# A change to a kernel

A Trainium2 kernel in Tile for eight cores. Each change is traced through the code before it is run; then its result is given, and at the end why.

## The inputs

From the reference program:

~~~python
D_MODEL = 1024
BATCH = 1
SEQ = 2048
DEPTH = 1
CHUNK = 64
N_META = 16
N_MIXERS = 3
POOL_WINDOWS = (2, 4, 8, 16)
N_POOL_GROUPS = len(POOL_WINDOWS)
POOL_GROUP = D_MODEL // N_POOL_GROUPS
N_HEADS = 8
HEAD_DIM = D_MODEL // N_HEADS
KV_LATENT = D_MODEL // 4
IDX_HEADS = 8
IDX_DIM = 64
TOPK_MAX = 256
Q_BLOCK = 128
CONV_WIDTH = 3
D_FF = -(-8 * D_MODEL // (3 * 256)) * 256
B_PROJ = D_MODEL + KV_LATENT + IDX_HEADS * IDX_DIM + IDX_DIM + IDX_HEADS
ALPHA = (2.0 * DEPTH) ** 0.25
BETA = (8.0 * DEPTH) ** -0.25
LN_EPS = 1e-5
kernel_name = "hybrid_pool_dsa_shortconv_deepnorm_trunk"
_drawn_inputs = setup_float32
def setup_float32(seed: int = 0) -> dict:
    key = jax.random.key(0)
    ks = iter(jax.random.split(key, 32))
    n_a, n_b, n_c = _n_of_kind(0), _n_of_kind(1), _n_of_kind(2)
    def nrm(shape, scale):
        return jax.random.normal(next(ks), shape, jnp.float32) * scale
    def near_one(shape):
        return 1.0 + nrm(shape, 0.02)
    d = D_MODEL
    return {
        "x": nrm((BATCH, SEQ, d), 1.0),
        "meta": nrm((N_META, d), 1.0),
        "a_w_in": nrm((n_a, d, d), d ** -0.5),
        "a_w_group": nrm((n_a, N_POOL_GROUPS, POOL_GROUP, POOL_GROUP), POOL_GROUP ** -0.5),
        "a_scale": near_one((n_a, d)),
        "a_w_out": nrm((n_a, d, d), BETA * d ** -0.5),
        "b_w_in": nrm((n_b, d, B_PROJ), d ** -0.5),
        "b_w_uk": nrm((n_b, N_HEADS, HEAD_DIM, KV_LATENT), HEAD_DIM ** -0.5),
        "b_w_uv": nrm((n_b, N_HEADS, KV_LATENT, HEAD_DIM), KV_LATENT ** -0.5),
        "b_w_out": nrm((n_b, d, d), BETA * d ** -0.5),
        "c_w_in": nrm((n_c, d, 3 * d), d ** -0.5),
        "c_conv": nrm((n_c, CONV_WIDTH, d), CONV_WIDTH ** -0.5),
        "c_w_out": nrm((n_c, d, d), BETA * d ** -0.5),
        "ln_mix_g": near_one((DEPTH, d)),
        "ln_mix_b": nrm((DEPTH, d), 0.02),
        "ffn_w_gu": nrm((DEPTH, d, 2 * D_FF), d ** -0.5),
        "ffn_w_down": nrm((DEPTH, D_FF, d), BETA * D_FF ** -0.5),
        "ln_ffn_g": near_one((DEPTH, d)),
        "ln_ffn_b": nrm((DEPTH, d), 0.02),
    }
def setup_float32(seed=0):
    import zlib
    import numpy as np
    out = dict(_drawn_inputs(seed))
    spreads = {}
    factors = {'meta': 8.0, 'a_scale': 6.832, 'ln_mix_b': 2.743, 'ln_ffn_g': 2.882, 'ln_ffn_b': 2.903}
    for name, (base, spread) in spreads.items():
        noise = np.random.default_rng([zlib.crc32(name.encode()), seed]).standard_normal(out[name].shape)
        drawn = base * np.exp(spread * noise) if base else spread * noise
        out[name] = __import__('jax').numpy.asarray(drawn.astype(out[name].dtype))
    for name, factor in factors.items():
        out[name] = (out[name] * factor).astype(out[name].dtype)
    return out
def setup_inputs():
    return {k: jnp.asarray(v).astype(jnp.bfloat16) for k, v in setup_float32(0).items()}
~~~

## The kernel

This version passes the check below.

~~~python
import concourse.bass as bass
from concourse import mybir
from concourse.libnrt import PhysicalAddress, get_fabric, logical_to_physical_core_id
from concourse.masks import make_identity
F32 = mybir.dt.float32
BF16 = mybir.dt.bfloat16
ACT = mybir.ActivationFunctionType
ALU = mybir.AluOpType
ACTE = mybir.EngineType.Activation
DVE = mybir.EngineType.DVE
PE = mybir.EngineType.PE
POOL = mybir.EngineType.Pool
SP = mybir.EngineType.SP
D = 1024
FF = 2816
NJ = FF // 128
TOK = 256
HALO = 16
W = HALO + TOK
ALPHA = 2.0 ** 0.25
EPS = 1e-5 / ALPHA**2
WINDOWS = (2, 4, 8, 16)
GROUP_ORDER = (3, 2, 1, 0)
JBLOCKS = ((0, 2), (2, 4), (4, 6), (6, 8), (8, 10), (10, 14), (14, 18), (18, 22))
SPLIT_J = 8
CH = 32
NCH = TOK // CH
QC = D // 4
def input_shard_spec():
    return {}
class Peers:
    def __init__(self, arm):
        self.me = arm.logical % 8
        first = arm.logical - self.me
        self.pa = [
            PhysicalAddress.from_phys(logical_to_physical_core_id(first + r, arm.node_id_4), node_id=arm.node_id_4)
            for r in range(8)
        ]
    def mask(self, src, dst):
        a, b = self.pa[src], self.pa[dst]
        return get_fabric().get_dma_mask(a.rid, int(a.se_id), b.rid, int(b.se_id))
    def send(self, cc, dst, pieces, sem):
        to = self.pa[dst]
        cc.remote_dma_fused(
            [
                bass.RemoteDMATransfer(
                    dma_engine_mask=self.mask(self.me, dst),
                    pieces=[
                        ([bass.Src(i)], [bass.Dst(o, rid=to.rid, pnc=to.pnc, write_sem=sem.sem)]) for i, o in pieces
                    ],
                )
            ]
        )
    def gathered(self, ranks):
        return sum(self.mask(r, 0).bit_count() for r in ranks)
def kernel(tc, ins, outs):
    nc = tc.nc
    out = outs[0][0]
    x, meta = ins["x"][0], ins["meta"]
    w_in, w_grp, w_out = ins["a_w_in"][0], ins["a_w_group"][0], ins["a_w_out"][0]
    w_gu, w_dn = ins["ffn_w_gu"][0], ins["ffn_w_down"][0]
    with (
        tc.sbuf_pool(name="keep", bufs=1) as keep,
        tc.psum_pool(name="psA", bufs=4) as psA,
        tc.psum_pool(name="psD", bufs=4) as psD,
        tc.manual_schedule(engines={PE, ACTE, DVE}),
    ):
        gu = keep.tile([128, 8, 2, FF], BF16, name="gu")
        recv = [[keep.tile([128, D], BF16, name=f"recv{c}_{b}") for b in range(2)] for c in range(NCH)]
        h1T = keep.tile([128, 8, TOK], BF16, name="h1T")
        ident = keep.tile([128, 128], BF16, name="ident")
        pair = keep.tile([128, CH], F32, name="pair")
        mask = keep.tile([128, 4, 6], F32, name="mask")
        cols = keep.tile([128, 24], F32, name="cols")
        g2q = keep.tile([128, QC], BF16, name="g2q")
        b2q = keep.tile([128, QC], BF16, name="b2q")
        half_neg = keep.tile([128, 1], F32, name="half_neg")
        eps = keep.tile([128, 1], F32, name="eps")
        n1 = keep.tile([128, 2, D], BF16, name="n1")
        warm = keep.tile([128, 512], BF16, name="warm")
        sc, lncol = cols[:, 0:8], cols[:, 8:24]
        nc.vector.memset(warm[:], 0.0)
        nc.vector.memset(half_neg[:], -0.5)
        nc.vector.memset(eps[:], EPS)
        def warm_up(n):
            for _ in range(n):
                ps = psA.tile([128, 512], F32, name="pa")
                nc.tensor.matmul(ps[:], warm[:, 0:128], warm[:], start=True, stop=True)
        with (
            tc.sbuf_pool(name="stats", bufs=3) as stats,
            tc.collective(replica_groups=[list(range(8))], shared_outs=[r[:] for rs in recv for r in rs], sems=NCH + 1) as cc,
        ):
            with tc.sbuf_pool(name="mix", bufs=1) as mix:
                xn = mix.tile([128, 2, D], BF16, name="xn")
                hal = mix.tile([HALO, D], BF16, name="hal")
                win = mix.tile([128, 8, D], BF16, name="win")
                wg = mix.tile([128, 4, 2, 256], BF16, name="wg")
                wo = mix.tile([128, 8, D], BF16, name="wo")
                xT = mix.tile([128, 8, W], BF16, name="xT")
                vT = mix.tile([128, 8, TOK], BF16, name="vT")
                yT = mix.tile([128, 8, TOK], BF16, name="yT")
                vecs = mix.tile([24, 128], BF16, name="vecs")
                ones = mix.tile([128, 2 * W], BF16, name="ones")
                def load_win(engine, g, k):
                    c = slice(256 * g, 256 * g + 256)
                    engine.dma_start(
                        win[:, k, c], w_in[128 * k.start : 128 * k.stop, c].rearrange("(k p) c -> p k c", p=128)
                    )
                dummy = stats.tile([128, 1], F32, name="dummy")
                nc.scalar.activation(dummy[:], half_neg[:], ACT.Silu)
                load_win(nc.scalar, GROUP_ORDER[0], slice(0, 4))
                for arm in tc.SwitchCoreId([SP]):
                    first = TOK * (arm.logical % 8)
                    own = x[first : first + TOK, :].rearrange("(t p) c -> p t c", t=2)
                    nc.sync.dma_start(xn[:, :, 0:512], own[:, :, 0:512])
                    nc.sync.dma_start(hal[:], x[first - HALO : first, :] if first else meta[:, :])
                    nc.sync.dma_start(xn[:, :, 512:1024], own[:, :, 512:1024])
                load_win(nc.sync, GROUP_ORDER[0], slice(4, 8))
                make_identity(nc, ident[:])
                for g in GROUP_ORDER[1:]:
                    load_win(nc.sync, g, slice(0, 8))
                nc.sync.dma_start(wg[:], w_grp.rearrange("g (k p) e -> p g k e", p=128))
                for i, v in enumerate((ins["a_scale"][0], ins["ln_mix_g"][0], ins["ln_mix_b"][0])):
                    nc.gpsimd.dma_start(vecs[8 * i : 8 * i + 8, :], v.rearrange("(k p) -> k p", p=128))
                for h in (1, 0):
                    nc.sync.dma_start(
                        wo[:, 4 * h : 4 * h + 4, :],
                        w_out[512 * h : 512 * h + 512, :].rearrange("(k p) c -> p k c", p=128),
                    )
                for a, b in JBLOCKS:
                    for s in range(2):
                        nc.sync.dma_start(
                            gu[:, :, s, 128 * a : 128 * b],
                            w_gu[:, FF * s + 128 * a : FF * s + 128 * b].rearrange("(k p) c -> p k c", p=128),
                        )
                for quarter, v in ((g2q, ins["ln_ffn_g"]), (b2q, ins["ln_ffn_b"])):
                    for q in range(4):
                        nc.sync.dma_start(
                            quarter[CH * q : CH * q + CH, :], v[0:1, QC * q : QC * q + QC].broadcast_to([CH, QC])
                        )
                nc.vector.memset(ones[:], 1.0)
                def x_transposed(b):
                    for i in range(4):
                        d = 4 * b + i
                        ps = psA.tile([128, 512], F32, name="pa")
                        for t in range(2):
                            nc.tensor.matmul(
                                ps[:, 128 * t : 128 * t + 128],
                                xn[:, t, 128 * d : 128 * d + 128],
                                ident[:],
                                start=True,
                                stop=True,
                            )
                        if d % 2:
                            nc.vector.tensor_copy(xT[:, d, HALO:W], ps[:, 0:TOK])
                        else:
                            nc.scalar.copy(xT[:, d, HALO:W], ps[:, 0:TOK])
                warm_up(5)
                x_transposed(0)
                ps = psD.tile([128, 512], F32, name="d")
                for d in range(8):
                    nc.tensor.matmul(
                        ps[:, HALO * d : HALO * d + HALO],
                        hal[:, 128 * d : 128 * d + 128],
                        ident[0:HALO, 0:HALO],
                        start=True,
                        stop=True,
                    )
                nc.vector.tensor_copy(xT[:, :, 0:HALO], ps[:, 0 : 8 * HALO].rearrange("p (d t) -> p d t", d=8))
                warm_up(1)
                with tc.sbuf_pool(name="pool_tmp", bufs=2) as tmp:
                    def project(g):
                        u = tmp.tile([128, 2, W], F32, name="u", bufs=4)
                        first = g == GROUP_ORDER[0]
                        ups = [(psD if first else psA).tile([128, 512], F32, name="d" if first else "pa") for c in range(2)]
                        for lo, hi in ((0, 4), (4, 8)) if first else ((0, 8),):
                            for c, ps in enumerate(ups):
                                m = 2 * g + c
                                for k in range(lo, hi):
                                    nc.tensor.matmul(
                                        ps[:, 0:W],
                                        win[:, k, 128 * m : 128 * m + 128],
                                        xT[:, k, :],
                                        start=k == 0,
                                        stop=k == 7,
                                    )
                                if hi == 8:
                                    nc.scalar.copy(u[:, c, :], ps[:, 0:W])
                                elif c == 0:
                                    x_transposed(1)
                        return u
                    def summed(g, u):
                        w = WINDOWS[g]
                        a = tmp.tile([128, 2, W], F32, name="a")
                        b = tmp.tile([128, 2, W], F32, name="b")
                        if w == 4:
                            nc.vector.tensor_tensor(a[:, :, 1:W], u[:, :, 1:W], u[:, :, 0 : W - 1], ALU.add)
                            nc.vector.tensor_tensor(b[:, :, 3:W], a[:, :, 3:W], a[:, :, 1 : W - 2], ALU.add)
                        else:
                            nc.vector.tensor_tensor_scan(
                                a[:].rearrange("p c t -> p (c t)"),
                                ones[:],
                                u[:].rearrange("p c t -> p (c t)"),
                                0.0,
                                ALU.mult,
                                ALU.add,
                            )
                            nc.gpsimd.tensor_tensor(
                                b[:, :, HALO:W], a[:, :, HALO:W], a[:, :, HALO - w : W - w], ALU.subtract
                            )
                        return b
                    def pooled(g, u, b):
                        nc.vector.scalar_tensor_tensor(
                            vT[:, 2 * g : 2 * g + 2, :],
                            b[:, :, HALO:W],
                            1.0 / WINDOWS[g],
                            u[:, :, HALO:W],
                            ALU.mult,
                            ALU.subtract,
                        )
                    def group(g):
                        for e in range(2):
                            m = 2 * g + e
                            ps = psA.tile([128, 512], F32, name="pa")
                            for k in range(2):
                                nc.tensor.matmul(
                                    ps[:, 0:TOK],
                                    wg[:, g, k, 128 * e : 128 * e + 128],
                                    vT[:, 2 * g + k, :],
                                    start=k == 0,
                                    stop=k == 1,
                                )
                            nc.scalar.mul(yT[:, m, :], ps[:, 0:TOK], sc[:, m : m + 1])
                    korder = [2 * g + c for g in GROUP_ORDER for c in range(2)]
                    st1 = [stats.tile([128, 12], F32, name="st1") for t in range(2)]
                    zs = [[psD.tile([128, 512], F32, name="d") for h in range(2)] for t in range(2)]
                    def mixed(t, h, lo, hi):
                        z = zs[t][h]
                        if lo == 0 and t == 0:
                            nc.tensor.matmul(z[:], ident[:], xn[:, t, 512 * h : 512 * h + 512], start=True, stop=False)
                        for i in range(lo, hi):
                            k = korder[i]
                            nc.tensor.matmul(
                                z[:],
                                yT[:, k, 128 * t : 128 * t + 128],
                                wo[:, k, 512 * h : 512 * h + 512],
                                start=i == 0 and t > 0,
                                stop=i == 7,
                            )
                    def measured(t, h):
                        z = zs[t][h]
                        if t:
                            nc.vector.tensor_tensor(z[:], z[:], xn[:, t, 512 * h : 512 * h + 512], ALU.add)
                        nc.vector.bn_stats(st1[t][:, 6 * h : 6 * h + 6], z[:])
                    u3 = project(3)
                    b3 = summed(3, u3)
                    u2 = project(2)
                    b2 = summed(2, u2)
                    pooled(3, u3, b3)
                    u1 = project(1)
                    ps = psA.tile([128, 512], F32, name="pa")
                    nc.tensor.matmul(ps[:, 0:24], vecs[:], ident[0:24, 0:24], start=True, stop=True)
                    nc.vector.tensor_scalar(sc[:, 0:2], ps[:, 0:2], 0.5 / ALPHA, None, ALU.mult)
                    nc.vector.tensor_scalar(sc[:, 2:8], ps[:, 2:8], 1.0 / ALPHA, None, ALU.mult)
                    nc.vector.tensor_copy(lncol, ps[:, 8:24])
                    b1 = summed(1, u1)
                    pooled(2, u2, b2)
                    pooled(1, u1, b1)
                    u0 = project(0)
                    nc.vector.tensor_tensor(
                        vT[:, 0:2, :], u0[:, :, HALO - 1 : W - 1], u0[:, :, HALO:W], ALU.subtract
                    )
                    group(3)
                    group(2)
                    group(1)
                    mixed(0, 0, 0, 4)
                    group(0)
                    mixed(0, 1, 0, 4)
                    mixed(0, 0, 4, 8)
                    measured(0, 0)
                    mixed(0, 1, 4, 8)
                    measured(0, 1)
                def deviation(t):
                    mv = stats.tile([128, 2], F32, name="mv")
                    nc.vector.bn_aggr(mv[:], st1[t][:])
                    ve = stats.tile([128, 1], F32, name="ve")
                    rstd = stats.tile([128, 1], F32, name="rstd")
                    nc.vector.tensor_scalar(ve[:], mv[:, 1:2], EPS, None, ALU.add)
                    nc.gpsimd.tensor_tensor(rstd[:], ve[:], half_neg[:], ALU.pow)
                    return mv[:, 0:1], rstd
                def normed(t, mu, rstd):
                    nb = stats.tile([128, 1], F32, name="nb")
                    nc.vector.scalar_tensor_tensor(nb[:], mu, -1.0, rstd[:], ALU.mult, ALU.mult)
                    nc.scalar.activation(n1[:, t, 0:512], zs[t][0][:], ACT.Identity, bias=nb[:], scale=rstd[:])
                    nc.vector.tensor_scalar(n1[:, t, 512:1024], zs[t][1][:], mu, rstd[:], ALU.subtract, ALU.mult)
                def half(cols, t):
                    return cols.rearrange("p (c i) -> p i c", c=NCH)[:, 16 * t : 16 * t + 16, :]
                def transposed(t):
                    for q in range(2):
                        ps = psA.tile([128, 512], F32, name="pa")
                        for i in range(4):
                            d = 4 * q + i
                            nc.tensor.matmul(
                                ps[:, 128 * i : 128 * i + 128],
                                n1[:, t, 128 * d : 128 * d + 128],
                                ident[:],
                                start=True,
                                stop=True,
                            )
                        for i in range(4):
                            d = 4 * q + i
                            o = half(h1T[:, d, :], t)
                            src = ps[:, 128 * i : 128 * i + 128].rearrange("p (i c) -> p i c", c=NCH)
                            if q:
                                nc.vector.tensor_scalar(
                                    o, src, lncol[:, d : d + 1], lncol[:, 8 + d : 9 + d], ALU.mult, ALU.add
                                )
                            else:
                                nc.scalar.activation(
                                    o, src, ACT.Identity, bias=lncol[:, 8 + d : 9 + d], scale=lncol[:, d : d + 1]
                                )
                normed(0, *deviation(0))
                mixed(1, 0, 0, 8)
                mixed(1, 1, 0, 3)
                transposed(0)
                measured(1, 0)
                mixed(1, 1, 3, 8)
                measured(1, 1)
                stats_b = deviation(1)
            with (
                tc.sbuf_pool(name="ffn", bufs=1, reuse_waits="tile") as ffn,
                tc.sbuf_pool(name="ffn2", bufs=3, reuse_waits="tile") as ffn2,
            ):
                aT = ffn.tile([128, NJ, TOK], BF16, name="aT")
                wd = ffn.tile([128, NJ, D], BF16, name="wd")
                for a, b in JBLOCKS:
                    nc.sync.dma_start(
                        wd[:, a:b, :], w_dn[128 * a : 128 * b, :].rearrange("(k p) c -> p k c", p=128)
                    )
                def gate_up(j, t=None):
                    n = TOK if t is None else 128
                    def take(cols):
                        if t is None:
                            return cols
                        return cols.rearrange("p (c i) -> p c i", c=NCH)[:, :, 16 * t : 16 * t + 16]
                    ps = psA.tile([128, 512], F32, name="pa")
                    for s in range(2):
                        for k in range(8):
                            nc.tensor.matmul(
                                ps[:, n * s : n * s + n],
                                gu[:, k, s, 128 * j : 128 * j + 128],
                                take(h1T[:, k, :]),
                                start=k == 0,
                                stop=k == 7,
                            )
                    sg = ffn2.tile([128, TOK], F32, name="sg")
                    gate, up, act = sg[:, 0:n], ps[:, n : 2 * n], take(aT[:, j, :])
                    nc.scalar.activation(gate, ps[:, 0:n], ACT.Silu)
                    if t is not None:
                        gate, up = (a.rearrange("p (c i) -> p c i", c=NCH) for a in (gate, up))
                    nc.vector.scalar_tensor_tensor(act, up, 1.0 / ALPHA, gate, ALU.mult, ALU.mult)
                for j in range(SPLIT_J):
                    if j == 2:
                        normed(1, *stats_b)
                    if j == SPLIT_J - 3:
                        transposed(1)
                    gate_up(j, 0)
                for j in range(SPLIT_J):
                    gate_up(j, 1)
                for j in range(SPLIT_J, NJ):
                    gate_up(j)
                nc.vector.memset(mask[:], 0.0)
                for b in range(4):
                    nc.vector.memset(mask[CH * b : CH * b + CH, b, :], 1.0)
                for b in range(1, 4):
                    nc.vector.tensor_tensor(
                        pair[:], pair[:] if b > 1 else ident[:, 0:CH], ident[:, CH * b : CH * b + CH], ALU.add
                    )
                nc.scalar.activation(dummy[:], eps[:], ACT.Sqrt)
                rows = out.rearrange("(r i c) d -> c (r i) d", c=NCH, i=CH)
                zc = [None] * NCH
                def down(c, lo, hi):
                    tok = slice(CH * c, CH * c + CH)
                    if lo == 0:
                        zc[c] = psD.tile([128, 512], F32, name="d")
                    z = zc[c]
                    for k in range(lo, hi):
                        for q in range(4):
                            nc.tensor.matmul(
                                z[CH * q : CH * q + CH, 0:QC],
                                aT[:, k, tok],
                                wd[:, k, QC * q : QC * q + QC],
                                start=k == 0,
                                stop=k == NJ - 1,
                            )
                    if lo == 0:
                        for i in range(2):
                            for q in range(4):
                                nc.tensor.matmul(
                                    z[CH * q : CH * q + CH, 128 * i : 128 * i + 128],
                                    h1T[:, 2 * q + i, tok],
                                    ident[:],
                                    start=False,
                                    stop=False,
                                )
                sts = [None] * NCH
                def measured2(c):
                    st = stats.tile([128, 1, 6], F32, name="st")
                    sts[c] = stats.tile([128, 4, 6], F32, name="stq")
                    nc.vector.bn_stats(st[:, 0, :], zc[c][:, 0:QC])
                    nc.vector.tensor_tensor(sts[c][:], mask[:], st[:].broadcast_to([128, 4, 6]), ALU.mult)
                def finish(c):
                    z = zc[c]
                    ps = psA.tile([128, 512], F32, name="pa")
                    for q in range(4):
                        nc.tensor.matmul(
                            ps[CH * q : CH * q + CH, 0:24],
                            pair[:],
                            sts[c][:].rearrange("p b s -> p (b s)"),
                            start=True,
                            stop=True,
                        )
                    mv = stats.tile([128, 2], F32, name="mv2")
                    std = stats.tile([128, 1], F32, name="std")
                    rstd = stats.tile([128, 1], F32, name="rstd2")
                    n2 = ffn2.tile([128, QC], F32, name="n2")
                    nc.vector.bn_aggr(mv[:], ps[:, 0:24])
                    nc.scalar.activation(std[:], mv[:, 1:2], ACT.Sqrt, bias=eps[:])
                    nc.vector.scalar_tensor_tensor(n2[:], z[:, 0:QC], mv[:, 0:1], g2q[:], ALU.subtract, ALU.mult)
                    nc.vector.reciprocal(rstd[:], std[:])
                    mine = ffn2.tile([128, QC], BF16, name="mine")
                    nc.vector.scalar_tensor_tensor(mine[:], n2[:], rstd[:], b2q[:], ALU.mult, ALU.add)
                    for arm in tc.SwitchCoreId([POOL, SP]):
                        p = Peers(arm)
                        last = c == NCH - 1
                        slot = recv[c][p.me // 4][CH * (p.me % 4) : CH * (p.me % 4) + CH, :]
                        pieces = [(mine[CH * q : CH * q + CH, :], slot[:, QC * q : QC * q + QC]) for q in range(4)]
                        if p.me or not last:
                            p.send(cc, 0, pieces, cc.sems[c + (last and p.me > 3)])
                        if p.me == 0:
                            first = CH if last else 0
                            near, far = recv[c][0][first:128, :], recv[c][1][:]
                            if last:
                                for q in range(4):
                                    nc.sync.dma_start(
                                        rows[c, 0:CH, QC * q : QC * q + QC], mine[CH * q : CH * q + CH, :]
                                    )
                                cc.wait_inc(cc.sems[c], p.gathered(range(1, 4)), acquire=[near])
                            else:
                                cc.wait_inc(cc.sems[c], p.gathered(range(8)), acquire=[near, far])
                            nc.sync.dma_start(rows[c, first:128, :], near)
                            if last:
                                cc.wait_inc(cc.sems[c + 1], p.gathered(range(4, 8)), acquire=[far])
                            nc.sync.dma_start(rows[c, 128:256, :], far)
                for c in range(NCH):
                    down(c, 0, 8)
                    if c:
                        finish(c - 1)
                    down(c, 8, NJ)
                    measured2(c)
                finish(NCH - 1)
~~~

## The check

Each version is built for the chip and then run in the instruction-level simulator with its race detector on. The run must end, and the outputs must be finite and agree with the reference within bounds. A version can fail by a data race, a semaphore race, a deadlock, NaN or inf, wrong values, a read of memory that it has not written, or a refusal by the build. The simulator fills memory that was never written with NaN and refuses most reads of bytes that still belong to an earlier tile. Tile gives a tile its slot at its first write; tiles of one tag take their slots in the order in which the code first writes them, while other ready work may be reordered; a deadlock over slots is found when the kernel is built.

## Change 1, to the kernel above

~~~diff
--- before.py
+++ after.py
@@ -72,6 +72,10 @@
         pair = keep.tile([128, CH], F32, name="pair")
         mask = keep.tile([128, 4, 6], F32, name="mask")
         cols = keep.tile([128, 24], F32, name="cols")
+        res = keep.tile([128, NCH - 1, QC], BF16, name="res")
+        g1q = keep.tile([128, QC], BF16, name="g1q")
+        b1q = keep.tile([128, QC], BF16, name="b1q")
+        scratch = tc.dram_tile([TOK, D], BF16, name="scratch")
         g2q = keep.tile([128, QC], BF16, name="g2q")
         b2q = keep.tile([128, QC], BF16, name="b2q")
         half_neg = keep.tile([128, 1], F32, name="half_neg")
@@ -92,20 +96,21 @@
         ):
             with tc.sbuf_pool(name="mix", bufs=1) as mix:
                 xn = mix.tile([128, 2, D], BF16, name="xn")
-                hal = mix.tile([HALO, D], BF16, name="hal")
+                hal = mix.tile([128, D], BF16, name="hal")
                 win = mix.tile([128, 8, D], BF16, name="win")
                 wg = mix.tile([128, 4, 2, 256], BF16, name="wg")
                 wo = mix.tile([128, 8, D], BF16, name="wo")
                 xT = mix.tile([128, 8, W], BF16, name="xT")
                 vT = mix.tile([128, 8, TOK], BF16, name="vT")
                 yT = mix.tile([128, 8, TOK], BF16, name="yT")
-                vecs = mix.tile([24, 128], BF16, name="vecs")
+                vecs = mix.tile([128, 128], BF16, name="vecs")
                 ones = mix.tile([128, 2 * W], BF16, name="ones")
                 def load_win(engine, g, k):
                     c = slice(256 * g, 256 * g + 256)
                     engine.dma_start(
                         win[:, k, c], w_in[128 * k.start : 128 * k.stop, c].rearrange("(k p) c -> p k c", p=128)
                     )
+                nc.gpsimd.memset(hal[:], 0.0)
                 dummy = stats.tile([128, 1], F32, name="dummy")
                 nc.scalar.activation(dummy[:], half_neg[:], ACT.Silu)
                 load_win(nc.scalar, GROUP_ORDER[0], slice(0, 4))
@@ -113,19 +118,19 @@
                     first = TOK * (arm.logical % 8)
                     own = x[first : first + TOK, :].rearrange("(t p) c -> p t c", t=2)
                     nc.sync.dma_start(xn[:, :, 0:512], own[:, :, 0:512])
-                    nc.sync.dma_start(hal[:], x[first - HALO : first, :] if first else meta[:, :])
+                    nc.sync.dma_start(hal[0:HALO, :], x[first - HALO : first, :] if first else meta[:, :])
                     nc.sync.dma_start(xn[:, :, 512:1024], own[:, :, 512:1024])
                 load_win(nc.sync, GROUP_ORDER[0], slice(4, 8))
                 make_identity(nc, ident[:])
+                nc.gpsimd.memset(vecs[:], 0.0)
                 for g in GROUP_ORDER[1:]:
                     load_win(nc.sync, g, slice(0, 8))
                 nc.sync.dma_start(wg[:], w_grp.rearrange("g (k p) e -> p g k e", p=128))
                 for i, v in enumerate((ins["a_scale"][0], ins["ln_mix_g"][0], ins["ln_mix_b"][0])):
                     nc.gpsimd.dma_start(vecs[8 * i : 8 * i + 8, :], v.rearrange("(k p) -> k p", p=128))
-                for h in (1, 0):
+                for k in (slice(4, 8), slice(2, 4), slice(0, 2)):
                     nc.sync.dma_start(
-                        wo[:, 4 * h : 4 * h + 4, :],
-                        w_out[512 * h : 512 * h + 512, :].rearrange("(k p) c -> p k c", p=128),
+                        wo[:, k, :], w_out[128 * k.start : 128 * k.stop, :].rearrange("(k p) c -> p k c", p=128)
                     )
                 for a, b in JBLOCKS:
                     for s in range(2):
@@ -133,7 +138,12 @@
                             gu[:, :, s, 128 * a : 128 * b],
                             w_gu[:, FF * s + 128 * a : FF * s + 128 * b].rearrange("(k p) c -> p k c", p=128),
                         )
-                for quarter, v in ((g2q, ins["ln_ffn_g"]), (b2q, ins["ln_ffn_b"])):
+                for quarter, v in (
+                    (g1q, ins["ln_mix_g"]),
+                    (b1q, ins["ln_mix_b"]),
+                    (g2q, ins["ln_ffn_g"]),
+                    (b2q, ins["ln_ffn_b"]),
+                ):
                     for q in range(4):
                         nc.sync.dma_start(
                             quarter[CH * q : CH * q + CH, :], v[0:1, QC * q : QC * q + QC].broadcast_to([CH, QC])
@@ -156,21 +166,25 @@
                         else:
                             nc.scalar.copy(xT[:, d, HALO:W], ps[:, 0:TOK])
                 warm_up(5)
-                x_transposed(0)
                 ps = psD.tile([128, 512], F32, name="d")
                 for d in range(8):
                     nc.tensor.matmul(
                         ps[:, HALO * d : HALO * d + HALO],
                         hal[:, 128 * d : 128 * d + 128],
-                        ident[0:HALO, 0:HALO],
+                        ident[:, 0:HALO],
                         start=True,
                         stop=True,
                     )
                 nc.vector.tensor_copy(xT[:, :, 0:HALO], ps[:, 0 : 8 * HALO].rearrange("p (d t) -> p d t", d=8))
-                warm_up(1)
+                x_transposed(0)
                 with tc.sbuf_pool(name="pool_tmp", bufs=2) as tmp:
+                    def sheet(name, g, bufs=2):
+                        flat = tmp.tile([128, 2 * W], F32, name=name, bufs=bufs)
+                        flat = flat[:, 0 : 2 * (WINDOWS[g] + TOK)]
+                        return flat, flat.rearrange("p (c t) -> p c t", c=2)
                     def project(g):
-                        u = tmp.tile([128, 2, W], F32, name="u", bufs=4)
+                        w = WINDOWS[g]
+                        flat, u = sheet("u", g, 4)
                         first = g == GROUP_ORDER[0]
                         ups = [(psD if first else psA).tile([128, 512], F32, name="d" if first else "pa") for c in range(2)]
                         for lo, hi in ((0, 4), (4, 8)) if first else ((0, 8),):
@@ -178,43 +192,36 @@
                                 m = 2 * g + c
                                 for k in range(lo, hi):
                                     nc.tensor.matmul(
-                                        ps[:, 0:W],
+                                        ps[:, 0 : w + TOK],
                                         win[:, k, 128 * m : 128 * m + 128],
-                                        xT[:, k, :],
+                                        xT[:, k, HALO - w : W],
                                         start=k == 0,
                                         stop=k == 7,
                                     )
                                 if hi == 8:
-                                    nc.scalar.copy(u[:, c, :], ps[:, 0:W])
+                                    nc.scalar.copy(u[:, c, :], ps[:, 0 : w + TOK])
                                 elif c == 0:
                                     x_transposed(1)
-                        return u
-                    def summed(g, u):
+                        return flat, u
+                    def summed(g, fu):
                         w = WINDOWS[g]
-                        a = tmp.tile([128, 2, W], F32, name="a")
-                        b = tmp.tile([128, 2, W], F32, name="b")
+                        flat, u = fu
+                        fa, a = sheet("a", g)
+                        fb, b = sheet("b", g)
                         if w == 4:
-                            nc.vector.tensor_tensor(a[:, :, 1:W], u[:, :, 1:W], u[:, :, 0 : W - 1], ALU.add)
-                            nc.vector.tensor_tensor(b[:, :, 3:W], a[:, :, 3:W], a[:, :, 1 : W - 2], ALU.add)
+                            nc.vector.tensor_tensor(a[:, :, 2 : w + TOK], u[:, :, 2 : w + TOK], u[:, :, 1 : w + TOK - 1], ALU.add)
+                            nc.vector.tensor_tensor(b[:, :, w : w + TOK], a[:, :, w : w + TOK], a[:, :, w - 2 : w + TOK - 2], ALU.add)
                         else:
-                            nc.vector.tensor_tensor_scan(
-                                a[:].rearrange("p c t -> p (c t)"),
-                                ones[:],
-                                u[:].rearrange("p c t -> p (c t)"),
-                                0.0,
-                                ALU.mult,
-                                ALU.add,
-                            )
-                            nc.gpsimd.tensor_tensor(
-                                b[:, :, HALO:W], a[:, :, HALO:W], a[:, :, HALO - w : W - w], ALU.subtract
-                            )
+                            nc.vector.tensor_tensor_scan(fa, ones[:, 0 : 2 * (w + TOK)], flat, 0.0, ALU.mult, ALU.add)
+                            nc.gpsimd.tensor_tensor(b[:, :, w : w + TOK], a[:, :, w : w + TOK], a[:, :, 0:TOK], ALU.subtract)
                         return b
-                    def pooled(g, u, b):
+                    def pooled(g, fu, b):
+                        w = WINDOWS[g]
                         nc.vector.scalar_tensor_tensor(
                             vT[:, 2 * g : 2 * g + 2, :],
-                            b[:, :, HALO:W],
-                            1.0 / WINDOWS[g],
-                            u[:, :, HALO:W],
+                            b[:, :, w : w + TOK],
+                            1.0 / w,
+                            fu[1][:, :, w : w + TOK],
                             ALU.mult,
                             ALU.subtract,
                         )
@@ -259,26 +266,26 @@
                     pooled(3, u3, b3)
                     u1 = project(1)
                     ps = psA.tile([128, 512], F32, name="pa")
-                    nc.tensor.matmul(ps[:, 0:24], vecs[:], ident[0:24, 0:24], start=True, stop=True)
+                    nc.tensor.matmul(ps[:, 0:24], vecs[:], ident[:, 0:24], start=True, stop=True)
                     nc.vector.tensor_scalar(sc[:, 0:2], ps[:, 0:2], 0.5 / ALPHA, None, ALU.mult)
                     nc.vector.tensor_scalar(sc[:, 2:8], ps[:, 2:8], 1.0 / ALPHA, None, ALU.mult)
                     nc.vector.tensor_copy(lncol, ps[:, 8:24])
                     b1 = summed(1, u1)
                     pooled(2, u2, b2)
                     pooled(1, u1, b1)
-                    u0 = project(0)
-                    nc.vector.tensor_tensor(
-                        vT[:, 0:2, :], u0[:, :, HALO - 1 : W - 1], u0[:, :, HALO:W], ALU.subtract
-                    )
+                    u0 = project(0)[1]
+                    nc.vector.tensor_tensor(vT[:, 0:2, :], u0[:, :, 1 : TOK + 1], u0[:, :, 2 : TOK + 2], ALU.subtract)
                     group(3)
                     group(2)
                     group(1)
                     mixed(0, 0, 0, 4)
                     group(0)
                     mixed(0, 1, 0, 4)
-                    mixed(0, 0, 4, 8)
+                    mixed(0, 0, 4, 6)
+                    mixed(0, 1, 4, 6)
+                    mixed(0, 0, 6, 8)
                     measured(0, 0)
-                    mixed(0, 1, 4, 8)
+                    mixed(0, 1, 6, 8)
                     measured(0, 1)
                 def deviation(t):
                     mv = stats.tile([128, 2], F32, name="mv")
@@ -365,6 +372,16 @@
                     if j == SPLIT_J - 3:
                         transposed(1)
                     gate_up(j, 0)
+                nc.gpsimd.dma_start(scratch.rearrange("(t p) d -> p t d", t=2), n1[:])
+                for q in range(4):
+                    nc.gpsimd.dma_start(
+                        res[CH * q : CH * q + CH, :, :],
+                        scratch.rearrange("(i c) (q d) -> q i c d", c=NCH, q=4)[q, :, 0 : NCH - 1, :],
+                    )
+                for c in range(NCH - 1):
+                    hg = ffn2.tile([128, QC], F32, name="hg")
+                    nc.gpsimd.tensor_tensor(hg[:], res[:, c, :], g1q[:], ALU.mult)
+                    nc.gpsimd.tensor_tensor(res[:, c, :], hg[:], b1q[:], ALU.add)
                 for j in range(SPLIT_J):
                     gate_up(j, 1)
                 for j in range(SPLIT_J, NJ):
@@ -393,7 +410,7 @@
                                 start=k == 0,
                                 stop=k == NJ - 1,
                             )
-                    if lo == 0:
+                    if lo == 0 and c == NCH - 1:
                         for i in range(2):
                             for q in range(4):
                                 nc.tensor.matmul(
@@ -407,6 +424,8 @@
                 def measured2(c):
                     st = stats.tile([128, 1, 6], F32, name="st")
                     sts[c] = stats.tile([128, 4, 6], F32, name="stq")
+                    if c < NCH - 1:
+                        nc.vector.tensor_tensor(zc[c][:, 0:QC], zc[c][:, 0:QC], res[:, c, :], ALU.add)
                     nc.vector.bn_stats(st[:, 0, :], zc[c][:, 0:QC])
                     nc.vector.tensor_tensor(sts[c][:], mask[:], st[:].broadcast_to([128, 4, 6]), ALU.mult)
                 def finish(c):
@@ -442,7 +461,7 @@
                             near, far = recv[c][0][first:128, :], recv[c][1][:]
                             if last:
                                 for q in range(4):
-                                    nc.sync.dma_start(
+                                    nc.gpsimd.dma_start(
                                         rows[c, 0:CH, QC * q : QC * q + QC], mine[CH * q : CH * q + CH, :]
                                     )
                                 cc.wait_inc(cc.sems[c], p.gathered(range(1, 4)), acquire=[near])
~~~

### Trace

1. The hunks, in order.
   - New `keep` tiles `res` [128,7,256], `g1q` and `b1q`, plus a DRAM tile `scratch` [256,1024].
   - `hal` and `vecs` grow to 128 partitions with a gpsimd memset; the halo DMA goes to `hal[0:HALO]`.
   - The `wo` load is cut into k 4–8, 2–4 and 0–2.
   - `g1q`/`b1q` are loaded by quarters.
   - The halo matmuls move before `x_transposed(0)`, and `warm_up(1)` goes.
   - `sheet` gives packed views of `u`, `a` and `b`; `project`, `summed`, `pooled` and the group-0 difference use width `w + TOK`.
   - The `vecs` matmul contracts over 128 rows, and `mixed(0, …)` is split at 6.
   - After the first gate loop, `n1` goes to `scratch`, then to `res`, then through `hg` on gpsimd.
   - `down` adds h1T only for c = 7; `measured2` adds `res` for c < 7.
   - Core 0's last own-row store moves to gpsimd.

2. Do the enlarged stationary operands read unwritten rows? `nc.gpsimd.memset(hal[:], 0.0)` covers all 128 rows before the DMA of rows 0–15. `nc.gpsimd.memset(vecs[:], 0.0)` covers 128 rows before three DMAs fill 0–23. The tile dependencies order each overwrite. Column t of `ident[:, 0:HALO]` picks row t and multiplies zeros elsewhere, so the values equal the old ones. `ident` is complete before either matmul.

3. Is the halo order sound on PE? The halo uses one `d` bank and x_transposed(0) uses `pa` banks. `project(3)` reads `xT[:, k, 0:272]`; columns 0–15 come from the halo copy and the rest from the transposes. k = 4..7 is written by `x_transposed(1)`, called after c = 0's first four matmuls and before the (4,8) pass. psD order is halo, two `ups`, then four `zs`, as before, each slot released by earlier reads. Nothing waits on a later instruction in that chain.

4. Windows with real numbers.
   - g = 3, w = 16: `xT[:, k, 0:272]`, the old range.
   - g = 2, w = 8: columns 8:272, width 264; flat is 528 of 544. The scan over `ones[:, 0:528]` gives S, and `a[8:264] - a[0:256]` is S[j]−S[j−8], the sum of eight elements ending at j. For the second channel both terms carry the same first-channel offset, which cancels.
   - g = 1, w = 4: a[2..259] = u[j]+u[j−1]; b[4..259] reads a[4..] and a[2..257], all written.
   - g = 0, w = 2: width 258; `u0[1:257] - u0[2:258]` is previous minus current, and the 0.5 sits in `sc[:, 0:2]`.
   
   Each PSUM output stays within 272 fp32, under a bank. Every element read was written.

5. Does the `mixed` split break accumulation? `korder` is 6,7,4,5,2,3,0,1. Trips 4–6 use k = 2,3 (group 1) and trips 6–8 use k = 0,1 (group 0); both groups are issued earlier. For t = 0 the start comes only from the `ident`/`xn` matmul and the stop only at i = 7. The two z tiles are different banks, so the interleave does not clear either group's bits. The three `wo` loads cover all eight k.

6. Does `res` hold the right tokens? `n1[p,t]` is token 128t+p, and `"(t p) d -> p t d"` writes that row. The read `"(i c) (q d) -> q i c d"` puts token 8i+c, columns 256q.., at partition 32q+i, chunk c. In h1T, column 32c+16t+i holds local token 128t+8i+c, so `down` row i of chunk c is token 8i+c. For c = 3, i = 20: token 163 = 128+35, t = 1, i' = 4, and 8·4+3 = 35 agrees. `z[32q+i, 0:256]` therefore gets its own residual.

7. Is the round trip ordered? `n1[:,1]` is written by `normed(1)` at j = 2, before the DMA at the end of that loop. The DMA skill page warns that one queue does not order dependent DMAs. Here the write and four reads name one tile from `tc.dram_tile`, so the generated semaphore wait on the first DMA lies between them. Its internals are not printed; nothing shows it bypassing the tracker.

8. Arithmetic on `res`: `hg` = res·g1q, then + b1q, both all-SBUF and legal for gpsimd. `g1q`/`b1q` are filled by four 32-row loads, covering 128 rows. Seven `hg` tiles over three slots are freed by the second op of each trip on the same engine. The result is n1·g+b in bf16, the same quantity h1T held. Chunk 7 keeps the matmul path, and c = 0..6 use `res`, so no chunk is doubled or missed.

9. `measured2` adds one PSUM input and one SBUF input into fp32 PSUM. The PSUM skill page allows one PSUM tensor input and 4-byte VectorE writes, so it is legal. The last `down` matmul has stop at k = 21 and the tile dependency precedes the add; `finish` reads the updated z. PE works on another `d` bank then. No cycle appears: gpsimd's `res` work depends on n1 and loads only, and sends depend on `finish` later.

10. Space, in bytes.
    - `keep`: gu 90112, recv 32768, h1T 4096, n1 4096, warm 1024, g2q/b2q 1024, ident, pair, mask and cols 576, two columns at most 64: 133760. New 3584+1024 gives 138368.
    - `mix`: 4096+2048+16384+4096+16384+4352+4096+4096+256+1088 = 56896. `pool_tmp`: 8×2176 = 17408.
    - Sum 212672, against about 208 KiB = 212992. All `stats` tags at three buffers add between 624 and 1344, which would pass that line by up to 1024.
    
    Does it all live at once? A slot is given at first write. `res` (3584) is first written after n1 is complete, long after `pool_tmp` closes, and most `stats` tags are also later. Without them the peak is about 209.4 KB, inside. Whether the pool reserves earlier is not printed, so this stays a real risk, not a finding.

11. The moved store: `nc.gpsimd.dma_start(rows[c, 0:CH, …], mine…)` sits in the POOL and SP arm. It writes rows 0–31 of chunk 7, while SP writes from row 32. The regions are disjoint and `mine` is fully written.

12. Weighing. No race, wrong index or unwritten read was found. The riskiest new access is the `scratch` round trip, closed by the tile dependency between the write and its four reads. The residual doubt is the SBUF total of step 10, which would be a refusal at build. The forecast is a pass, with refusal as the alternative.

Verdict before the run: it passes the check (chance of passing: 66 in 100).

### Result

The version was refused by the build.

~~~text
ValueError: Not enough space for pool "pool_tmp" with 17 kb per partition, max_allocated=0 in MemoryType.SB. There was 15.84375 kb per partition left
Pool allocated at kernel.py:207
~~~

## Trying a fix

Step 10 found it: `pool_tmp` needs 17408 bytes (17 kb), and 15.84375 kb, or 16224, is left beside `keep`, `mix` and `stats`. The 4608 new `keep` bytes cause it. Only three `u` buffers are needed, since `pooled(3, u3, b3)` precedes `u0`.

~~~diff
--- before.py
+++ after.py
@@ -185,5 +185,5 @@
                     def project(g):
                         w = WINDOWS[g]
-                        flat, u = sheet("u", g, 4)
+                        flat, u = sheet("u", g, 3)
                         first = g == GROUP_ORDER[0]
                         ups = [(psD if first else psA).tile([128, 512], F32, name="d" if first else "pa") for c in range(2)]
~~~

Seven buffers of 2176 bytes take 15232, below the 16224 left by 992. `u0` takes the slot of `u3`, whose last reader, `pooled(3, u3, b3)`, stands before `project(1)`, so no cycle arises. The later `ffn` and `ffn2` pools need 67072 bytes after `mix` closes and fit. What remains is a fault the refusal hid, chiefly in the `scratch` round trip. Chance of passing: 83 in 100.

The patched version passed the check.

Step 10 did not find the fault, as the text before the patch says: it listed the refusal as a risk, and step 12 forecast a pass. The build accepts the patched version and the check passes, so the allocation fault is cured for the check; the patched version was not run on a chip. All parts of change 1 stay. What goes is one `u` buffer: the first copy into `u0` must now wait until the readers of `u3` have finished. That order was already acyclic, since `pooled(3, u3, b3)` waits for nothing in `project(0)`.

## Why change 1 failed

A pool is charged as a block where it is opened, beside every pool still open there, whether or not their tiles have been written. The refusal of `pool_tmp` shows it. Before the change the same pools left 3424 bytes to spare. `hal` and `vecs` cost nothing more, since they grew only in partitions; the three new SBUF tiles in `keep` overran that margin.

On a chip. The build refuses this version, so no program exists and nothing reaches a chip.

The trace in hindsight. Step 10 went wrong in its last paragraph. Its sums hold: 138368 + 56896 + 17408 = 212672, and 3 × 208 to 3 × 448 = 624 to 1344 bytes for `stats`, against about 208 KiB. It then escaped with "A slot is given at first write", as if `res` and the late `stats` tags cost nothing until written. That rule says when a tile gets its slot, not when a pool's space is charged.

The printed code puts the bytes in one total: `keep` and `stats` are opened before `pool_tmp` and stay open around it. Even the low `stats` figure gives 213296, which is some hundreds of bytes over the limit; the padded one is about 1,200 over. If the limit were exactly 212992, the shortfall of 1184 would leave 160 bytes that the printed tiles do not explain.

The trace named the true candidate, a refusal over SBUF, then called it "not a finding" in favour of a pass. The forecast in step 12 fell with it. The patched version keeps the `scratch` round trip and the window arithmetic as they were and passes, which agrees with steps 4, 6 and 7.

To carry over. When a change adds tiles to a pool that stays open around others, sum every pool open at the same point at its full size, all tags and buffers, without discounting tiles that are first written later. Growth in partitions alone costs nothing; growth in bytes per partition does, once it passes the padding and the largest tile of its tag.
